# A change to a kernel

A Trainium2 kernel in raw Bass. Each change is traced through the code before it is run; then its result is given, and at the end why.

## The inputs

From the reference program:

~~~python
D_MODEL = 1024
BATCH = 1
SEQ = 1024
DEPTH = 2
GRID_W = 64
CTX_LEN = 256
ATT_HEADS = 8
ATT_KV_HEADS = 2
ATT_HEAD_DIM = 64
ATT_WIDTH = ATT_HEADS * ATT_HEAD_DIM
KV_WIDTH = ATT_KV_HEADS * ATT_HEAD_DIM
WINDOW = 128
BLOCK = 128
ROPE_BASE = 10000.0
M_HEADS = 4
M_HEAD_DIM = 128
M_WIDTH = M_HEADS * M_HEAD_DIM
CONV_K = 5
CHUNK = 128
N_DIR = 2
MIX_WIDTH = ATT_WIDTH + M_WIDTH
EPS = 1e-6
SPLIT_SIZES = (ATT_WIDTH, KV_WIDTH, KV_WIDTH, ATT_WIDTH, M_WIDTH, M_WIDTH, M_WIDTH, M_WIDTH, M_WIDTH, N_DIR * M_HEADS, N_DIR * M_HEADS)
IN_COLS = 2 * ATT_WIDTH + 2 * KV_WIDTH + 5 * M_WIDTH + 2 * N_DIR * M_HEADS
DEPTH_2 = 1
MIX_WIDTH_2 = D_MODEL
N_MIXERS = 4
GROUP_WIDTH = MIX_WIDTH_2 // N_MIXERS
ATT_HEADS_2 = 4
ATT_VDIM = GROUP_WIDTH // ATT_HEADS_2
ATT_QK = ATT_VDIM // 2
Q_BLOCK = 128
CONV_WIDTH = 31
CONV_GROUPS = 4
FNET_GROUPS = 4
SGU_CHUNK = 128
SGU_GROUPS = 4
D_FF = 4 * D_MODEL
A_COLS = 3 * GROUP_WIDTH
B_COLS = 2 * GROUP_WIDTH
C_COLS = GROUP_WIDTH
def setup_inputs(seed=0):
    out = dict(first_inputs(seed))
    for name, value in second_inputs(seed + 1).items():
        if name != "x":
            out[name + "_2"] = value
    return out
def setup_inputs(seed=0):
    import zlib
    import numpy as np
    out = dict(_drawn_inputs(seed))
    spreads = {}
    factors = {'norm_g': 4.315, 'conv_b': 24.695, 'sink': 8.0, 'head_g': 5.747}
    for name, (base, spread) in spreads.items():
        noise = np.random.default_rng([zlib.crc32(name.encode()), seed]).standard_normal(out[name].shape)
        drawn = base * np.exp(spread * noise) if base else spread * noise
        out[name] = __import__('jax').numpy.asarray(drawn.astype(out[name].dtype))
    for name, factor in factors.items():
        out[name] = (out[name] * factor).astype(out[name].dtype)
    return out
~~~

## The kernel

This version passes the check below. Parts that the changes do not touch are left out, as marked.

~~~python
from contextlib import ExitStack
import numpy as np
import concourse.bass as bass
from concourse import mybir
F32 = mybir.dt.float32
BF16 = mybir.dt.bfloat16
F16 = mybir.dt.float16
F32R = mybir.dt.float32r
ACT = mybir.ActivationFunctionType
ALU = mybir.AluOpType
AX_X = mybir.AxisListType.X
P = 128
D_MODEL = 1024
KT = D_MODEL // P
SEQ, CTX = 1024, 256
NX, NC = SEQ // P, CTX // P
NTOK = SEQ + CTX
NTILE = NX + NC
DEPTH = 2
HEADS, KV, DH = 8, 2, 64
MH, MD = 4, 128
# ... lines 22 to 50 left out
def host_constants():
# ... lines 52 to 58 left out
    sel_hl = np.zeros((100, 2 * MH, P), f)
# ... lines 60 to 86 left out
    rows = np.concatenate([-side * (pos - P * tile), side + 0 * pos], 0)
# ... lines 88 to 108 left out
    rows, four = np.arange(P)[:, None, None], np.arange(4)[None, :, None]
# ... lines 110 to 121 left out
def host_layout(inputs):
    f = np.float32
    def rows(w):
# ... lines 125 to 151 left out
    cut = np.cumsum((HEADS * DH, KV * DH, KV * DH, HEADS * DH, MW, MW, MW, MW, MW, 2 * MH, 2 * MH))
# ... lines 153 to 189 left out
def build(nc, A, out):
    with ExitStack() as ctx:
# ... lines 192 to 227 left out
        XH, XL, V_TM, TW, TS = 0, 10240, 20480, 22016, 38400
        QT, KR, CST, ROWS, TRIG, ROPE, ACC = 26112, 31232, 33920, 36504, 39064, 41112, 42904
# ... lines 230 to 235 left out
        def part(at, *shape):
            n = int(np.prod(shape))
            assert at + n <= ARENA, (at, shape)
            return shaped(arena[:, at:at + n], shape)
        def rounded(name, at, *shape):
            n = int(np.prod(shape))
            assert at + n <= ARENA, (at, shape)
            return shaped(nc.alloc_sbuf_tensor_at(f"{name}_sb", [P, n], F32R, offset=arena_at + 4 * at)[:, :], shape)
# ... lines 244 to 249 left out
        v_tm = part(V_TM, NTILE + 2, P)
        ada_first = ([part(XL + 2048 * u, 2 * D_MODEL) for u in range(4)], [part(TW + at, D_MODEL) for at in (3072, 7168)],
                     small[:, 1024:2048].rearrange("p (n m) -> p n m", n=2), part(XL + 9216, 512))
        ada_late = [part(ROWS + 2048 + 2048 * u, 2 * D_MODEL) for u in range(2)]
        ada_next = (ada_late, [w[:, 0:D_MODEL] for w in ada_late], part(CST + 2432, 2, 512), part(CST + 1920, 512))
        tm_raw = [apart(f"tm_raw{b}", TW + 8192 * (b % 2), KT, n) for b, n in enumerate(TM_WIDTH)]
        tm_lo = [rounded(f"tm_lo{b}", TW + 8192 * (b % 2), KT, n) for b, n in enumerate(TM_WIDTH)]
        tm_hi = [rounded(f"tm_hi{b}", TW + 8192 * (b % 2) + 4096, KT, n) for b, n in enumerate(TM_WIDTH)]
# ... lines 258 to 264 left out
        ft_lo = [rounded(f"ft_lo{u}", TW + 2048 * u, KT, P) for u in range(2)]
        ft_hi = [rounded(f"ft_hi{u}", TW + 2048 * u + 1024, KT, P) for u in range(2)]
        q_t = part(QT, 4, NTILE, P)
        q_flat = part(QT, 4, NTOK)
        k_raw = part(KR, P + KV * NTOK)
        cst = [part(CST + 1292 * u, 1292) for u in range(2)]
        cos_t, sin_t = part(TRIG, SEQ), part(TRIG + 1024, SEQ)
        rope_a = [part(ROPE + 1024 * u, SEQ) for u in range(2)]
        rope_b = [part(ROPE + 2048 + 1024 * u, SEQ) for u in range(2)]
# ... lines 274 to 280 stand in the diff
        prob_t = [[part(XL + 3776 + NKEY * (2 * u + g), NKEY // P, P) for g in range(KV)] for u in range(2)]
        q_hl = [[rounded(f"q_hl{u}{g}", at + 512 * g, 4, P) for g in range(KV)] for u, at in enumerate((ACC + 6552, XH + 7424))]
        az_st = [part(XH + 8704 + 512 * u, 4, P) for u in range(2)]
        k_hi = rounded("k1_hi", ACC + 3864, P + KV * NTOK)
        k_lo = rounded("k1_lo", KR, P + KV * NTOK)
# ... lines 286 to 290 left out
        dec_y = [part(XL + 6152 + 512 * d, MH, P) for d in range(2)]
        p_t = [part(XL + 7176 + 512 * d, MH, P) for d in range(2)]
# ... lines 293 to 298 stand in the diff
        att_hi = [rounded(f"att_hi{t}", ROWS + 2560 + 512 * t, 4, P) for t in range(2)]
        att_lo = [rounded(f"att_lo{t}", ROWS + 3584 + 512 * t, 4, P) for t in range(2)]
        mix_hi = [rounded(f"mix_hi{u}", XL + 5120 + 1024 * u, KT, P) for u in range(2)]
        mix_lo = [rounded(f"mix_lo{u}", XL + 7168 + 1024 * u, KT, P) for u in range(2)]
# ... lines 303 to 312 left out
        gate_x, gate_c, final_g = part(ACC, D_MODEL), part(ACC + 1024, D_MODEL), part(ACC + 1024, D_MODEL)
        sq_junk = part(CST + 1408, MW)
        sq_last = part(ROWS, D_MODEL)
        ps = ctx.enter_context(nc.psum_tensor("ps", [P, 8, 512], F32))
# ... lines 317 to 319 left out
        xp_hi, xp_lo = rounded("xp_hi", XNT, KT, SEQ), rounded("xp_lo", YT, KT, SEQ)
# ... lines 321 to 404 left out
        def dram(name, shape):
            return nc.dram_tensor(f"{name}_dram", shape, F32).ap()
        z_dram = [dram(f"z_{l}", [NTILE, P, MW]) for l in range(DEPTH)]
        o_dram = [dram(f"o_{l}", [NTILE, P, MW]) for l in range(DEPTH)]
# ... lines 409 to 414 stand in the diff
            return NTILE if l < DEPTH - 1 else NX
        nt_sq, nt_ms, nt_rs, nt_xs, nt_tr, nt_ev_first, nt_ev_second, nt_mod, nt_hi, nt_lo = [nc.alloc_semaphore(name=n) for n in (
# ... lines 417 to 429 left out
        def first_block_layer(l, block, sems):
# ... lines 431 to 438 left out
            def sem_per_layer(name):
                return {l: sem(name)}
# ... lines 441 to 452 left out
            ada_after = ada_sems("after", 2) if l < DEPTH - 1 else None
# ... lines 454 to 458 left out
            pads = sem_per_layer("pads")
            ft_w, ft_w_hi, ft_w_lo = sem_per_slot("ft_w"), sem("ft_w_hi"), sem("ft_w_lo")
            mqk_out = [sem(f"mqk_out{u}") for u in range(2)]
            m_ld = [[sem(f"m_ld{d}{u}") for u in range(2)] for d in range(2)]
            ft_trig, ft_mm, ft_ev, ft_rope_a, ft_rope, ft_conv, ft_silu = [sem_per_layer(n) for n in (
                "ft_trig", "ft_mm", "ft_ev", "ft_rope_a", "ft_rope", "ft_conv", "ft_silu")]
            ft_sin, ft_swap = sem_per_layer("ft_sin"), sem_per_slot("ft_swap")
            ft_az_st = sem_per_slot("ft_az_st")
            ft_chain = {l: Chain(sem("ft_chain"))}
            g_abs, g_ln, g_rows, g_exp, g_tr, g_cols = [sem_per_layer(n) for n in (
# ... lines 469 to 471 left out
            a_mask = sem_per_layer("a_mask")
            a_az = sem_per_slot("a_az")
            a_q, a_s, a_nm, a_e, a_t, a_t_act, a_t_dve, a_pv = [sem_per_layer(n) for n in (
                "a_q", "a_s", "a_nm", "a_e", "a_t", "a_t_act", "a_t_dve", "a_pv")]
            a_sink, a_sink_e, a_inv, a_spread, a_gated, a_out = [sem_per_layer(n) for n in (
                "a_sink", "a_sink_e", "a_inv", "a_spread", "a_gated", "a_out")]
            a_inv_out, a_inv_in = sem("a_inv_out"), sem("a_inv_in")
# ... lines 479 to 486 stand in the diff
            p_w, p_fg = sem_per_layer("p_w"), sem_per_layer("p_fg") if l == DEPTH - 1 else None
            p_x, p_o, p_z = [sem_per_slot(n) for n in ("p_x", "p_o", "p_z")]
            p_store = stored if l < DEPTH - 1 else [into_second[f"p_store{u}"] for u in range(2)]
            p_sig, p_hg, p_sq, p_ms, p_rs, p_hn, p_hz, p_tr, p_ev, p_lo, p_att, p_mm, p_gated, p_new = [sem_per_layer(n) for n in (
# ... lines 491 to 494 left out
            def query_blocks(body):
                nt = layer_tiles(l)
# ... lines 497 to 500 left out
            def tm_products():
                made = []
                for b in range(4):
                    for t in range(NTILE if b >= 2 else layer_tiles(l)):
# ... lines 505 to 511 left out
            def mlstm_steps(step, ctx_outputs):
                for j in range(NTILE):
                    tiles = (NX + j, NTILE - 1 - j) if j < NC else (j - NC, NX - 1 - (j - NC))
                    after = None if j == NTILE - 1 else NX + j + 1 if j < NC - 1 else j + 1 - NC
# ... lines 516 to 522 stand in the diff
                    for view, name in CONSTS:
                        sp.dma_start(view, A[name]).then_inc(const_ld, 16)
                def load_main(of, s, bufs, k):
# ... lines 526 to 528 left out
                    sp.dma_start(bufs[k % n], A["w_ada"][of, k][:, 0:2 * D_MODEL]).then_inc(s["ld"][k % n], 16)
                def load_gate(of, s, bufs, k):
                    sp.wait_ge(s["use"], KT + max(0, k - 1))
                    sp.dma_start(bufs[k % 2], A["w_ada"][of, k][:, 2 * D_MODEL:]).then_inc(s["ld"][k % 2], 16)
# ... lines 533 to 536 left out
                def load_first_tm(of, n):
                    at = slice(2 * n, 2 * n + 2)
                    sp.dma_start(tm_raw[0][:, at, :], A["w_tm0"][of][:, at, :]).then_inc(tm_w0[n], 16)
                def modulation():
                    if l == 0:
                        for t in range(3):
                            load_x(l, t)
                        sp.dma_start(ada_first[2], A["b_ada"][l]).then_inc(ada_own["b_ld"], 16)
# ... lines 545 to 551 left out
                def norm_tm(l):
# ... lines 553 to 556 left out
                    sp.dma_start(tm_raw[1], A["w_tm1"][l]).then_inc(tm_w[1], 16)
# ... lines 558 to 568 left out
                    for i, (b, t) in enumerate(made):
                        if t == 0 and b in (1, 2):
                            sp.wait_ge(tm_mm, i)
                            sp.dma_start(tm_raw[b + 1], A[f"w_tm{b + 1}"][l]).then_inc(tm_w[b + 1], 16)
                        if l == 0 and b == 1 and t < KT:
                            load_gate(l, ada_own, ada_first[1], t)
                        if t == 0 and b == 3:
                            sp.wait_ge(tm_mm, i)
                            for n in (1, 2):
                                sp.dma_start(ft_raw[n % 2], A["w_ft"][l, n - 1]).then_inc(ft_w[l][n % 2], 16)
# ... lines 579 to 587 left out
                def ft(l):
                    sp.wait_ge(nt_tr, tile_no(l, NTILE))
                    sp.dma_start(cos_t, A["cos"]).then_inc(ft_trig[l], 16)
                    sp.dma_start(sin_t, A["sin"]).then_inc(ft_trig[l], 16)
                    sp.dma_start(wmask, A["wmask"].bitcast(BF16).rearrange("p b e k -> p b (e k)")).then_inc(a_mask[l], 16)
                    for n in range(3, F_TILES):
                        sp.wait_ge(ft_mm[l], n - 1)
                        sp.dma_start(ft_raw[n % 2], A["w_ft"][l, n - 1]).then_inc(ft_w[l][n % 2], 16)
                        if n - 2 < N_K + 5:
                            swap_halves(l, n - 2)
                def attention(l):
                    nt = layer_tiles(l)
                    for u in range(2):
                        sp.wait_ge(ft_az_st[l][u], 16 * 2)
                    def load_az(b, u):
                        sp.dma_start(az_st[u], az_dram[l][:, :, b, :].rearrange("j p n -> p j n")).then_inc(a_az[l][u], 16)
                    load_az(0, 0)
# ... lines 605 to 610 stand in the diff
                        if b > 0:
                            sp.wait_ge(a_inv_in, 32 * b)
# ... lines 613 to 617 left out
                        for g in range(KV):
                            row = inv_dram[l][b, g:HEADS:KV].unsqueeze(0).to_broadcast([DH, 4, P])
# ... lines 620 to 623 left out
                def mlstm(l):
                    nt = layer_tiles(l)
                    for u in range(4):
# ... lines 627 to 632 stand in the diff
                                sp.wait_ge(m_del[l], 2 * (j - 2) + d + 1)
# ... lines 634 to 639 stand in the diff
                    mlstm_steps(step, nt > NX)
                def output(l):
                    nt = layer_tiles(l)
                    if l == DEPTH - 1:
# ... lines 644 to 650 stand in the diff
                    def load_in(t, u):
                        sp.dma_start(x_in[u], x_dram[l][t]).then_inc(p_x[l][u], 16)
# ... lines 653 to 656 left out
                        sp.wait_ge(p_hz[l], t + 1)
                        load(t + 2, u)
                    for t in range(2):
                        load(t, t)
                        load_in(t, t)
                    if l < DEPTH - 1:
                        sp.dma_start(ada_next[2], A["b_ada"][l + 1]).then_inc(ada_after["b_ld"], 16)
                        sp.wait_ge(p_first, 1)
                        for k in range(2):
                            load_main(l + 1, ada_after, ada_next[0], k)
                    next_loads(0, 0)
                    next_loads(1, 1)
                    for t in range(nt):
# ... lines 670 to 694 left out
                        if l == DEPTH - 1 and t == 2:
                            sp.wait_ge(p_first, 1)
                            sp.dma_start(uv_raw, A["w_uv2"]).then_inc(next_ld, 16)
                            sp.dma_start(g_row, A["norm1_g"]).then_inc(next_ld, 16)
# ... lines 699 to 712 left out
            def _(pe):
# ... lines 714 to 829 left out
                def attention(l):
                    pe.wait_ge(a_mask[l], 16)
                    pe.wait_ge(ft_ev[l], F_TILES - 1)
                    def scores(s, b, u, h, n_win):
                        j, g = h // 2, h % 2
                        if j == 0:
                            pe.wait_ge(a_q[l], 2 * b + g + 1)
# ... lines 837 to 878 left out
                    def query_block(b, u, n_win, next_win):
                        s0 = b * HEADS
                        later = not isinstance(b, int) or b > 0
                        for h in range(HEADS):
# ... lines 883 to 885 left out
                            elif next_win is not None:
                                scores(s0 + h + 2, b + 1, 1 - u, h + 2 - HEADS, next_win)
                            if h == 1 and later:
                                values(b - 1, 3, 0 if isinstance(b, int) and b > NX else WIN)
# ... lines 890 to 900 left out
                    last = layer_tiles(l) - 1
                    values(last, 3, WIN if last < NX else 0)
                    spread_inverse(last, last % 2)
                def mlstm(l):
# ... lines 905 to 930 stand in the diff
                            mm = pe.transpose(ps[:, 3, h * P:(h + 1) * P], st[:, MH + h, :], ident[:, :])
                        mm.then_inc(m_k[l], 1)
                    def scores(n, d):
                        c = n - 2 * (NTILE - nt)
                        if not isinstance(c, int) or c > 0:
                            pe.wait_ge(m_p[l], c)
                        for h in range(MH):
                            st = qk_ring[d][n // 2 % 2]
                            mm = pe.matmul(ps[:, 0, h * P:(h + 1) * P], st[:, MH + h, :], st[:, h, :], start=True, stop=True)
                        mm.then_inc(m_s[l], 1)
                    def back(n, d, tile, outputs):
                        mv = mv_ring[d][n // 2 % 2]
                        if outputs:
                            c = n - 2 * (NTILE - nt)
                            pe.wait_ge(m_p[l], c + 1)
                            pe.wait_ge(m_qs[l], c + 1)
                            if not isinstance(c, int) or c > 0:
                                pe.wait_ge(m_h[l], c)
                            if not isinstance(n, int) or n >= 2:
                                pe.wait_ge(m_c[l], n - 1)
# ... lines 951 to 954 left out
                            mm.then_inc(m_num[l], 1)
                        pe.wait_ge(m_kw[l], n + 1)
                        if not isinstance(n, int) or n > 0:
                            pe.wait_ge(m_c[l], n)
# ... lines 959 to 961 left out
                        mm.then_inc(m_del[l], 1)
# ... lines 963 to 974 left out
                def output(l):
# ... lines 976 to 1035 left out
                    pe.wait_ge(m_h[l], 2 * nt)
                    pe.wait_ge(m_c[l], 2 * NTILE)
# ... lines 1038 to 1064 left out
            def _(dve):
# ... lines 1066 to 1075 left out
                def rows_of(s, of, rows, bias, bank):
                    dve.wait_ge(s["b_ld"], 16)
                    dve.wait_ge(s["use"], KT)
                    dve.tensor_tensor(rows, ps[:, bank, :], bias[:, 0, :], ALU.add).then_inc(s["row"], 1)
                def columns_of(s, of, bank):
# ... lines 1081 to 1086 left out
                    dve.scalar_tensor_tensor(out=mod_scale[:, :, :], in0=mod[:, :, KT:2 * KT], scalar=1.0,
                                             in1=norm_g[:, of, :].unsqueeze(1).to_broadcast([P, 2, KT]), op0=ALU.add, op1=ALU.mult).then_inc(s["mod"], 1)
# ... lines 1089 to 1111 left out
                def low_piece(n):
                    at = slice(2 * n, 2 * n + 2)
                    dve.wait_ge(tm_w_hi, n + 1)
                    dve.tensor_tensor(tm_lo[0][:, at, :], tm_raw[0][:, at, :], tm_hi[0][:, at, :].bitcast(F32), ALU.subtract).then_inc(tm_w_lo, 1)
                def low_tm(b):
                    dve.wait_ge(tm_w_hi, b + 4)
                    dve.tensor_tensor(tm_lo[b], tm_raw[b], tm_hi[b].bitcast(F32), ALU.subtract).then_inc(tm_w_lo, 1)
# ... lines 1119 to 1203 left out
                def low_ft(n):
                    u = n % 2
                    dve.wait_ge(ft_w_hi, n)
                    dve.tensor_tensor(ft_lo[u], ft_raw[u], ft_hi[u].bitcast(F32), ALU.subtract).then_inc(ft_w_lo, 1)
# ... lines 1208 to 1265 left out
                def rows(g):
                    return slice(g * DH, (g + 1) * DH)
                def split_keys(l, g):
# ... lines 1269 to 1271 left out
                    dve.tensor_tensor(k_lo[other, at], k_raw[own, at], k_hi[own, at].bitcast(F32), ALU.subtract).then_inc(a_kl[l], 1)
                    dve.wait_ge(a_kl[l], g + 1)
                    dve.tensor_tensor(k_lo[own, at], k_raw[own, at], k_hi[own, at].bitcast(F32), ALU.subtract).then_inc(a_k[l], 1)
# ... lines 1275 to 1337 left out
                def attention(l):
# ... lines 1339 to 1354 left out
                    def gate_out(b, u):
                        dve.wait_ge(a_pv[l], 4 * b + 4)
                        dve.wait_ge(a_az[l][u], (8 * (b - u) if not isinstance(b, int) else 16 * (b // 2)) + 16)
# ... lines 1358 to 1365 left out
                    def query_block(b, u, n_win, next_win):
                        s0 = HEADS * b
                        later = not isinstance(b, int) or b > 0
                        for h in range(HEADS):
# ... lines 1370 to 1377 left out
                            elif next_win is not None:
# ... lines 1379 to 1381 left out
                                dve.tensor_tensor(sink_e[:, u, :], neg_max[:, u, :], sink[:, l, :], ALU.add).then_inc(a_sink[l], 1)
                            if h == 0 and later:
# ... lines 1384 to 1394 stand in the diff
                    last = layer_tiles(l) - 1
                    invert(last, last % 2)
                    gate_out(last, last % 2)
                    divide(last)
                def mlstm(l):
                    nt = layer_tiles(l)
# ... lines 1401 to 1406 left out
                    dve.memset(c_state, 0.0).then_inc(m_init[l], 1)
                    def before(n, d, tile):
                        c = n - 2 * (NTILE - nt)
                        dve.wait_ge(m_m[l], c + 1)
                        if not isinstance(c, int) or c >= 2:
                            dve.wait_ge(m_d[l], c - 1)
                        a_col = cols[:, 0].rearrange("p t r -> p (t r)")
                        for h in range(MH):
                            ins = dve.scalar_tensor_tensor(out=dec_y[d][:, h, :], in0=ps[:, 1, h * P:(h + 1) * P],
# ... lines 1416 to 1427 stand in the diff
                        dve.wait_ge(m_d[l], c + 1)
                        dve.tensor_tensor(p_t[d], ps[:, 0, :].rearrange("p (h t) -> p h t", h=MH), dec_y[d], ALU.mult)\
                            .then_inc(m_p[l], 1)
                    def denominators(n, d, tile):
                        c = n - 2 * (NTILE - nt)
                        ch.start(3 * c)
                        dve.wait_ge(m_num[l], c + 1)
# ... lines 1435 to 1440 left out
                    def after(n, d, tile, outputs):
                        if outputs:
                            denominators(n, d, tile)
                        dve.wait_ge(m_del[l], n + 1)
                        dec = decay_b[:, :, :].rearrange("p n j -> p (n j)")
                        for h in range(MH):
                            c_h = c_state[:, d * MH + h, :]
                            ins = dve.scalar_tensor_tensor(out=c_h, in0=c_h, scalar=dec[:, bass.ds((d * MH + h) * NTILE + tile, 1)],
                                                           in1=ps[:, 6 + h // 2, (MD + 1) * (h % 2):(MD + 1) * (h % 2 + 1)],
                                                           op0=ALU.mult, op1=ALU.add)
                        ins.then_inc(m_c[l], 1)
# ... lines 1452 to 1463 left out
                def output(l):
# ... lines 1465 to 1477 left out
                    def residual(t, u, gate):
                        dve.wait_ge(gt_ev, 1 if t < NX else 2)
                        dve.wait_ge(p_mm[l], t + 1)
                        if not isinstance(t, int) or t > 0:
# ... lines 1482 to 1484 left out
                        dve.wait_ge(p_x[l][u], (8 * (t - u) if not isinstance(t, int) else 16 * (t // 2)) + 16)
                        if not isinstance(t, int) or t >= 2:
                            dve.wait_ge(p_store[u], 8 * (t - u) if not isinstance(t, int) else 16 * (t // 2))
                        dve.tensor_tensor(x_new[l][u], gated, x_in[u], ALU.add).then_inc(p_new[l], 1)
                        if l == DEPTH - 1:
                            if t == nt - 1:
                                dve.wait_ge(into_second["uv_high"], 1)
                                dve.tensor_tensor(uv_lo[:, 0:2, :], uv_raw[:, 0:2, :], uv_hi[:, 0:2, :].bitcast(F32), ALU.subtract)\
# ... lines 1493 to 1495 left out
                            if t == nt - 1:
                                dve.wait_ge(into_second["ev_act"], 1)
                                for half in range(2):
                                    at = slice(4 * half, 4 * half + 4)
                                    ins = dve.tensor_tensor(xp_lo[:, at, 0:P], ps[:, half, :].rearrange("p (k q) -> p k q", k=4),
                                                            xp_hi[:, at, 0:P].bitcast(F32), ALU.subtract)
                                ins.then_inc(into_second["ev_dve"], 1)
                            dve.wait_ge(f_rs, t + 1)
                            dve.scalar_tensor_tensor(out=x_new[l][u], in0=x_new[l][u], scalar=stat[:, 2, 4:5], in1=final_g,
                                                     op0=ALU.mult, op1=ALU.mult).then_inc(f_x, 1)
                    def mix_low(t, u):
                        dve.wait_ge(p_ev[l], t + 1)
                        for j in range(MH):
                            ins = dve.scalar_tensor_tensor(out=mix_lo[u][:, 4 + j, :], in0=ps[:, 4 + u, j * P:(j + 1) * P],
                                                           scalar=head_g[:, l, j:j + 1], in1=mix_hi[u][:, 4 + j, :].bitcast(F32),
                                                           op0=ALU.mult, op1=ALU.subtract)
                        ins.then_inc(p_lo[l], 1)
                    def scale_lead():
# ... lines 1514 to 1518 left out
                        for n in range(2):
                            c = 5 + n
                            dve.wait_ge(into_second["rs"], n + 1)
                            dve.scalar_tensor_tensor(out=nx_lead[n], in0=(x_first, x_res[:, 1, :])[n], scalar=stat[:, 2, c:c + 1], in1=g_row,
                                                     op0=ALU.mult, op1=ALU.mult).then_inc(into_second["xs"], 1)
                    if l == DEPTH - 1:
                        dve.wait_ge(p_fg[l], 16)
                    dve.wait_ge(m_sum, nt)
                    for t in range(2):
                        heads_norm(t, t % 2)
                    mix_low(0, 0)
                    heads_norm(2, 0)
                    mix_low(1, 1)
# ... lines 1532 to 1558 left out
            def _(act):
# ... lines 1560 to 1655 left out
                def ft(l):
# ... lines 1657 to 1659 left out
                    act.activation(row_b, ps_flat[64:100, 0:NTOK], ACT.Copy).then_inc(ft_ev[l], 1)
# ... lines 1661 to 1679 left out
                    act.activation(row_i, row_w, ACT.Ln, bias=1.0).then_inc(g_ln[l], 1)
# ... lines 1681 to 1694 left out
                    def gate_exponentials():
                        act.wait_ge(g_rows[l], 1)
                        act.activation(row_w, row_w, ACT.Exp, bias=k_scale[0:36, :]).then_inc(g_exp[l], 1)
                        act.activation(row_i, row_i, ACT.Exp).then_inc(g_exp[l], 1)
# ... lines 1699 to 1756 left out
                def mlstm(l):
                    nt = layer_tiles(l)
                    def weigh_keys(n, d, tile):
                        act.wait_ge(m_k[l], n + 1)
                        if not isinstance(n, int) or n >= 2:
                            act.wait_ge(m_del[l], n - 1)
# ... lines 1763 to 1766 left out
                        ins.then_inc(m_kw[l], 1)
                    def decays(n, d):
                        c = n - 2 * (NTILE - nt)
                        act.wait_ge(m_y[l], c + 1)
                        act.activation(dec_y[d], dec_y[d], ACT.Exp, scale=-1.0, bias=k_scale[:, :]).then_inc(m_d[l], 1)
                    def divide(n, d, tile):
# ... lines 1773 to 1782 left out
                        ins.then_inc(m_h[l], 1)
# ... lines 1784 to 1800 left out
                    act.wait_ge(m_init[l], 1)
                    ahead(0, 0, NX, nt > NX)
                    mlstm_steps(step, nt > NX)
                def output(l):
                    nt = layer_tiles(l)
                    def gate(t, u):
                        act.wait_ge(p_o[l][u], (8 * (t - u) if not isinstance(t, int) else 16 * (t // 2)) + 16)
# ... lines 1808 to 1848 left out
                    act.wait_ge(m_del[l], 2 * NTILE)
# ... lines 1850 to 1898 left out
            def _(pool):
# ... lines 1900 to 1920 left out
                def attention(l):
                    def split_queries(b):
                        for g in range(KV):
                            if b >= 2:
                                pool.wait_ge(a_s[l], HEADS * (b - 2) + 7 + g)
                            if b + g > 0:
                                pool.wait_ge(a_q[l], 2 * b + g)
# ... lines 1928 to 1930 left out
                            pool.tensor_tensor(q[other, :, :], q_t[own, :, b, :], q[own, :, :].bitcast(F32), ALU.subtract).then_inc(a_q[l], 1)
# ... lines 1932 to 1936 left out
                    def divide(b):
                        pool.wait_ge(a_q[l], 2 * min(b + 3, layer_tiles(l)))
                        pool.wait_ge(a_gated[l], b + 1)
                        pool.wait_ge(a_inv_in, 32 * b + 32)
                        pool.tensor_tensor(att_t[:, :, b, :], att_t[:, :, b, :], inv_st[b % 2], ALU.mult).then_inc(a_out[l], 1)
                        pool.wait_ge(a_out[l], b + 1)
# ... lines 1943 to 1963 stand in the diff
                    pool.tensor_copy(hi, att_t[:, :, t, :]).then_inc(p_att[l], 1)
                    pool.wait_ge(p_att[l], 2 * t + 1)
                    pool.tensor_tensor(lo, att_t[:, :, t, :], hi.bitcast(F32), ALU.subtract).then_inc(p_att[l], 1)
# ... lines 1967 to 1975 stand in the diff
                    def join(n, d, tile):
# ... lines 1977 to 1987 stand in the diff
                    pool.wait_ge(m_del[l], 2 * NTILE)
                    def heads(t, u):
# ... lines 1990 to 1992 left out
                        pool.wait_ge(p_z[l][u], (8 * (t - u) if not isinstance(t, int) else 16 * (t // 2)) + 16)
                        if not isinstance(t, int) or t >= 2:
# ... lines 1995 to 2023 left out
        def second_block(number, block, sems):
# ... lines 2025 to 2088 left out
            def _(sp):
                def load_x(t):
                    sp.dma_start(x_res[:, t, :], x_dram[DEPTH][t]).then_inc(x_ld[t], 16)
                def load_ft(n):
# ... lines 2093 to 2096 left out
                    sp.dma_start(f2_raw[n % 2], A["w_ft2"][n]).then_inc(f2_ld[n % 2], 16)
# ... lines 2098 to 2104 left out
                for view, name in CONST2:
                    sp.dma_start(view, A[name]).then_inc(const2, 16)
                sp.wait_ge(uv_mm, NX)
                sp.dma_start(v_raw, A["w_v2"]).then_inc(v_ld, 16)
                sp.dma_start(k_base[TERMS:ROWS2, :], A["alibi_k"]).then_inc(kb_ld, 16)
# ... lines 2110 to 2112 left out
                sp.dma_start(rep_raw, A["rep"]).then_inc(rep_ld, 16)
# ... lines 2114 to 2116 left out
                sp.dma_start(dft_s, A["dft_s"]).then_inc(tab_ld, 16)
                for m in range(2):
                    sp.wait_ge(d_s[m], 4 * NX)
                sp.dma_start(wo_raw[0], A["w_out2"][0]).then_inc(wo_ld[0], 16)
                sp.wait_ge(d_t, 8 * NX)
                sp.dma_start(wo_raw[1], A["w_out2"][1]).then_inc(wo_ld[1], 16)
                for t in range(NX):
                    load_x(t)
                def load_up(g, u):
                    sp.dma_start(w_up[u], A["w_up"][g]).then_inc(up_ld[u], 16)
                def load_down(g):
                    sp.dma_start(w_down, A["w_down"][g]).then_inc(dn_ld, 16)
# ... lines 2129 to 2135 left out
                sp.dma_start(g2_row, A["norm2_g"]).then_inc(g2_ld, 16)
# ... lines 2137 to 2147 left out
                sp.dma_start(w_last, A["w_down"][GROUPS - 1]).then_inc(last_ld, 16)
                sp.wait_ge(dn_mm, 16 * (GROUPS - 1))
                sp.dma_start(final_g2, A["final_g2"]).then_inc(fg_ld, 16)
# ... lines 2151 to 2157 left out
            def _(pe):
# ... lines 2159 to 2177 left out
                def tm_terms(to, t, k, w_hi, w_lo):
                    rows = slice(t * P, (t + 1) * P)
# ... lines 2180 to 2233 left out
                def repeat_keys(n):
                    rows, pair = slice(32 * (n % 4), 32 * (n % 4) + 32), (2, 3, 2, 3, 2, 3, 1, 0)[n]
# ... lines 2236 to 2248 left out
                def attention():
# ... lines 2250 to 2282 left out
                    def query_block(b, u):
                        last, first = b == NX - 1, b == 0
# ... lines 2285 to 2397 left out
                def output():
                    def product(t, u):
                        rows = slice(t * P, (t + 1) * P)
# ... lines 2401 to 2416 left out
                def mlp():
# ... lines 2418 to 2445 left out
                    def down(g, u, hi=w_down_hi, lo=w_down_lo):
                        pe.wait_ge(dn_lo, g + 1)
                        pe.wait_ge(h_low, FT * g + FT)
                        for t in range(NX):
                            for c in range(2):
# ... lines 2451 to 2453 left out
                                at, cols, rows = ps[:, 4 + (2 * t + c) % 4, :], slice(512 * c, 512 * (c + 1)), slice(t * P, (t + 1) * P)
# ... lines 2455 to 2475 left out
            def _(dve):
# ... lines 2477 to 2498 left out
                def low_rows(n, hi, lo, t):
                    s, u, cols = norm_sems[n], t % 2, slice(t * P, (t + 1) * P)
                    dve.wait_ge(s["ev_act"], t + 1)
                    for half in range(2):
                        at = slice(4 * half, 4 * half + 4)
                        ins = dve.tensor_tensor(lo[:, at, cols], ps[:, 2 * u + half, :].rearrange("p (k q) -> p k q", k=4),
                                                hi[:, at, cols].bitcast(F32), ALU.subtract)
                    ins.then_inc(s["ev_dve"], 1)
# ... lines 2507 to 2768 left out
            def _(act):
# ... lines 2770 to 2884 left out
                def attention():
# ... lines 2886 to 2899 left out
                    def attended(b):
                        act.wait_ge(d_pv, 2 * b + 2)
                        act.activation(y_t[:, 0:2, b * P:(b + 1) * P], ps[:, 6, 0:2 * P].rearrange("p (j q) -> p j q", j=2), ACT.Copy).then_inc(d_y, 1)
# ... lines 2903 to 3076 left out
~~~

## The check

Each version is built for the chip and then run in the instruction-level simulator with its race detector on. The run must end, and the outputs must be finite and agree with the reference within bounds. A version can fail by a data race, a semaphore race, a deadlock, NaN or inf, wrong values, a read of memory that it has not written, or a refusal by the build. The simulator fills memory that was never written with NaN and refuses most reads of bytes that still belong to an earlier tile.

## Change 1, to the kernel above

~~~diff
--- before.py
+++ after.py
@@ -274,7 +274,7 @@
         row_a, row_b, row_m, row_i, row_w = [arena[0:36, ROWS + NTOK * n:ROWS + NTOK * (n + 1)] for n in range(5)]
         acc = part(ACC, 1292)
         mqk_st = [part(ACC + 1292 + NTOK * u, NTOK) for u in range(2)]
-        row_hl = [rounded(f"row_hl{n}", ROWS + NTOK * n, NTOK) for n in range(2)]
+        row_hl = rounded("row_hl", ROWS, NTOK)
         sel_raw, sel_hl = part(ROWS + 4 * NTOK, 2 * MH, P), rounded("sel_hl", ROWS + 4 * NTOK, 2 * MH, P)
         att_t = part(XH, 4, NTILE, P)
         prob = [part(XH + 5120 + NKEY * u, NKEY) for u in range(2)]
@@ -293,6 +293,7 @@
         q_w = [part(XL + 8200 + 512 * d, MH, P) for d in range(2)]
         k_w = [part(XL + 9224 + 512 * d, MH, P) for d in range(2)]
         qk_ring = [[part(TW + 2048 * d + 1024 * u, 2 * MH, P) for u in range(2)] for d in range(2)]
+        q_row = [[part(42656 + 1024 * d + 512 * u, MH, P) for u in range(2)] for d in range(2)]
         mv_ring = [[part(CST + 384 + 1032 * d + 516 * u, MH, MD + 1) for u in range(2)] for d in range(2)]
         w_out, w_out_lo = apart("w_out_raw", QT, KT, D_MODEL), rounded("w_out_lo", QT, KT, D_MODEL)
         w_out_hi = [rounded(f"w_out_hi{n}", at, 4, D_MODEL) for n, at in enumerate((XL, ACC + 2048))]
@@ -409,6 +410,7 @@
         mv_dram = [dram(f"mv_{l}", [NTILE, P, MH, MD]) for l in range(DEPTH)]
         mqk_dram = [dram(f"mqk_{l}", [NTILE, P, 2 * MH, P]) for l in range(DEPTH)]
         inv_dram = [dram(f"inv_{l}", [NTILE, HEADS, P]) for l in range(DEPTH)]
+        rows_dram = [dram(f"rows_{l}", [2, MH, NTOK]) for l in range(DEPTH)]
         az_dram = [dram(f"az_{l}", [4, P, NTILE, P]) for l in range(DEPTH)]
         x_dram = [A["xall"]] + [dram(f"x_{l + 1}", [NTILE, P, D_MODEL]) for l in range(DEPTH)]
         def layer_tiles(l):
@@ -479,8 +481,8 @@
             by_dma = min(NX, layer_tiles(l) - 1)
             a_qh, a_kh, a_kl, a_k, a_t2 = [sem_per_layer(n) for n in ("a_qh", "a_kh", "a_kl", "a_k", "a_t2")]
             a_chain, a_fin = {l: Chain(sem("a_chain"))}, {l: Chain(sem("a_fin"))}
-            m_s, m_k, m_m, m_w, m_y, m_d, m_kw, m_qs, m_p, m_num, m_del, m_c, m_h, m_init = [sem_per_layer(n) for n in (
-                "m_s", "m_k", "m_m", "m_w", "m_y", "m_d", "m_kw", "m_qs", "m_p", "m_num", "m_del", "m_c", "m_h", "m_init")]
+            m_s, m_k, m_m, m_rows_out, m_y, m_d, m_kw, m_qs, m_p, m_num, m_del, m_c, m_h, m_init = [sem_per_layer(n) for n in (
+                "m_s", "m_k", "m_m", "m_rows_out", "m_y", "m_d", "m_kw", "m_qs", "m_p", "m_num", "m_del", "m_c", "m_h", "m_init")]
             m_chain = {l: Chain(sem("m_chain"))}
             m_inv = sem_per_layer("m_inv")
             m_sel_ld, m_zero, m_high, m_rows = sem("m_sel_ld"), sem("m_zero"), sem("m_high"), sem("m_rows")
@@ -516,7 +518,10 @@
                     step(j, tiles, ctx_outputs or j >= NC, after, ctx_outputs or j >= NC - 1)
             def second_visit(j):
                 return j == NC - 1 or j >= NC + NX // 2
-            HIGH_AT = {3: (0,), 4: (1, 2), 5: (3,), 6: (4, 5), 7: (6,), 8: (7,)}
+            HIGH_AT = {3: (0, 1), 4: (2, 3), 5: (4, 5), 6: (6,), 7: (7,)}
+            def state_ld(j):
+                with_outputs = [i for i in range(j % 2, j + 1, 2) if layer_tiles(l) > NX or i >= NC]
+                return 32 * (j // 2 + 1) + 16 * len(with_outputs)
             @block.sync
             def _(sp):
                 if l == 0:
@@ -605,6 +610,8 @@
                     load_az(1, 1)
                     sp.wait_ge(g_cols[l], 4)
                     sp.dma_start(sel_raw[0:100, :, :], A["sel_hl"]).then_inc(m_sel_ld, 16)
+                    for d in range(2):
+                        sp.dma_start(rows_dram[l][d], row_i[32 * d:32 * d + MH, :]).then_inc(m_rows_out[l], 16)
                     for b in range(by_dma):
                         u = b % 2
                         sp.wait_ge(a_inv[l], b + 1)
@@ -627,6 +634,7 @@
                         sp.wait_ge(tm_out[u], 16 * ((TM_ALL - u + 3) // 4))
                     for u in range(2):
                         sp.wait_ge(mqk_out[u], 16 * 4)
+                    sp.wait_ge(m_rows_out[l], 32)
                     def step(j, tiles, outputs, next_tile, next_outputs):
                         for d in range(2):
                             if j >= 2:
@@ -634,6 +642,9 @@
                             first = 0 if outputs else MH
                             sp.dma_start(qk_ring[d][j % 2][:, first:, :], mqk_dram[l][tiles[d], :, first:, :]).then_inc(m_ld[d][j % 2], 16)
                             sp.dma_start(mv_ring[d][j % 2][:, :, 0:MD], mv_dram[l][tiles[d]]).then_inc(m_ld[d][j % 2], 16)
+                            if outputs:
+                                rows = rows_dram[l][d, :, tiles[d] * P:(tiles[d] + 1) * P].unsqueeze(0).to_broadcast([P, MH, P])
+                                sp.dma_start(q_row[d][j % 2], rows).then_inc(m_ld[d][j % 2], 16)
                         if j == 1:
                             sp.wait_ge(a_out[l], nt)
                             sp.dma_start(w_out, A["w_out"][l]).then_inc(p_w[l], 16)
@@ -644,7 +655,7 @@
                         sp.dma_start(final_g, A["final_g"]).then_inc(p_fg[l], 16)
                     sp.wait_ge(m_h[l], 2 * nt)
                     sp.wait_ge(m_del[l], 2 * NTILE)
-                    sp.wait_ge(m_w[l], 2 * nt)
+                    sp.wait_ge(m_qs[l], 2 * nt)
                     def load(t, u):
                         sp.dma_start(o_in[u], o_dram[l][t]).then_inc(p_o[l][u], 16)
                         sp.dma_start(z_in[u], z_dram[l][t]).then_inc(p_z[l][u], 16)
@@ -905,26 +916,20 @@
                     nt = layer_tiles(l)
                     pe.wait_ge(a_out[l], nt)
                     pe.wait_ge(m_init[l], 1)
-                    pe.wait_ge(m_high, 3)
-                    pe.wait_ge(m_rows, 2)
+                    pe.wait_ge(m_high, 2)
+                    pe.wait_ge(m_rows, 1)
                     def front(n, d, tile, outputs):
                         st = qk_ring[d][n // 2 % 2]
-                        pe.wait_ge(m_ld[d][n // 2 % 2], 32 * (n // 4) + 32)
+                        pe.wait_ge(m_ld[d][n // 2 % 2], state_ld(n // 2))
                         if outputs:
                             c = n - 2 * (NTILE - nt)
                             first = isinstance(c, int) and c == 0
                             if not first:
                                 pe.wait_ge(m_y[l], c)
                             for h in range(MH):
-                                mm = pe.matmul(ps[:, 1, h * P:(h + 1) * P], sel_hl[0:100, d * MH + h, :], row_hl[0][0:100, bass.ts(tile, P)],
+                                mm = pe.matmul(ps[:, 1, h * P:(h + 1) * P], sel_hl[0:100, d * MH + h, :], row_hl[0:100, bass.ts(tile, P)],
                                                start=True, stop=True)
                             mm.then_inc(m_m[l], 1)
-                            if not first:
-                                pe.wait_ge(m_qs[l], c)
-                            for h in range(MH):
-                                mm = pe.matmul(ps[:, 2, h * P:(h + 1) * P], sel_hl[0:100, d * MH + h, :], row_hl[1][0:100, bass.ts(tile, P)],
-                                               start=True, stop=True)
-                            mm.then_inc(m_w[l], 1)
                         if not isinstance(n, int) or n > 0:
                             pe.wait_ge(m_kw[l], n)
                         for h in range(MH):
@@ -1384,11 +1389,11 @@
                                 invert(b - 1, 1 - u)
                             if h == 4 and b > by_dma:
                                 divide(b - 1)
-                            if isinstance(b, int) and b == NX - 1 and h in (4, 5):
-                                low_rows(h - 4)
-                    def low_rows(n):
-                        dve.wait_ge(m_high, n + 1)
-                        dve.tensor_tensor(row_hl[n][64:100, :], (row_m, row_i)[n], row_hl[n][0:36, :].bitcast(F32), ALU.subtract).then_inc(m_rows, 1)
+                            if b == NX - 1 and h == 4:
+                                low_rows()
+                    def low_rows():
+                        dve.wait_ge(m_high, 1)
+                        dve.tensor_tensor(row_hl[64:100, :], row_m, row_hl[0:36, :].bitcast(F32), ALU.subtract).then_inc(m_rows, 1)
                     head_max(0, 0, 0, WIN)
                     head_max(1, 0, 1, WIN)
                     query_blocks(query_block)
@@ -1416,12 +1421,6 @@
                                                            scalar=a_col[:, bass.ds(tile * 36 + 32 * d + h, 1)], in1=tri[:, d, :],
                                                            op0=ALU.subtract, op1=ALU.max)
                         ins.then_inc(m_y[l], 1)
-                        dve.wait_ge(m_w[l], c + 1)
-                        if not isinstance(c, int) or c >= 2:
-                            dve.wait_ge(m_num[l], c - 1)
-                        st = qk_ring[d][n // 2 % 2]
-                        dve.tensor_tensor(q_w[d], ps[:, 2, :].rearrange("p (h t) -> p h t", h=MH), st[:, 0:MH, :], ALU.mult)\
-                            .then_inc(m_qs[l], 1)
                     def weigh(n, d):
                         c = n - 2 * (NTILE - nt)
                         dve.wait_ge(m_s[l], c + 1)
@@ -1943,21 +1942,19 @@
                     for b in range(2, layer_tiles(l)):
                         split_queries(b)
                         divide(b - 2)
-                        n = b // 2 - 1
-                        if b > 6:
-                            continue
-                        pool.wait_ge(a_q[l], 2 * b + 2)
+                        if b in (2, 3, 6):
+                            pool.wait_ge(a_q[l], 2 * b + 2)
+                        if b == 2:
+                            zeros = v_tm[32:64, 0:1, :].to_broadcast([32, NTILE, P])
+                            pool.tensor_copy(row_hl[32:64, :].rearrange("p (t n) -> p t n", n=P), zeros).then_inc(m_zero, 1)
+                            pool.wait_ge(m_zero, 1)
+                        if b == 3:
+                            pool.tensor_copy(row_hl[0:36, :], row_m).then_inc(m_high, 1)
+                            pool.wait_ge(m_high, 1)
                         if b == 6:
                             pool.wait_ge(m_sel_ld, 16)
                             pool.tensor_copy(sel_hl[0:100, :, :], sel_raw[0:100, :, :]).then_inc(m_high, 1)
-                            pool.wait_ge(m_high, 3)
-                        elif b % 2 == 0:
-                            zeros = v_tm[32:64, 0:1, :].to_broadcast([32, NTILE, P])
-                            pool.tensor_copy(row_hl[n][32:64, :].rearrange("p (t n) -> p t n", n=P), zeros).then_inc(m_zero, 1)
-                            pool.wait_ge(m_zero, n + 1)
-                        else:
-                            pool.tensor_copy(row_hl[n][0:36, :], (row_m, row_i)[n]).then_inc(m_high, 1)
-                            pool.wait_ge(m_high, n + 1)
+                            pool.wait_ge(m_high, 2)
                     for b in range(layer_tiles(l) - 2, by_dma):
                         divide(b)
                 def attended(t, hi, lo):
@@ -1967,9 +1964,18 @@
                 def mlstm(l):
                     nt = layer_tiles(l)
                     pool.wait_ge(a_out[l], nt)
-                    pool.wait_ge(m_rows, 2)
-                    for t in range(2):
-                        attended(t, att_hi[t], att_lo[t])
+                    pool.wait_ge(m_rows, 1)
+                    pool.wait_ge(m_rows_out[l], 32)
+                    pool.wait_ge(m_init[l], 1)
+                    def weigh_queries(n, d, outputs):
+                        if not outputs:
+                            return
+                        c = n - 2 * (NTILE - nt)
+                        slot = n // 2 % 2
+                        pool.wait_ge(m_ld[d][slot], state_ld(n // 2))
+                        if c >= 2:
+                            pool.wait_ge(m_num[l], c - 1)
+                        pool.tensor_tensor(q_w[d], q_row[d][slot], qk_ring[d][slot][:, 0:MH, :], ALU.mult).then_inc(m_qs[l], 1)
                     def low_out(k):
                         pool.wait_ge(w_high, k + 1)
                         pool.tensor_tensor(w_out_lo[:, k, :], w_out[:, k, :], w_out_hi[k // 4][:, k % 4, :].bitcast(F32), ALU.subtract).then_inc(w_low, 1)
@@ -1977,11 +1983,18 @@
                         pool.wait_ge(m_h[l], n - 2 * (NTILE - nt) + 1)
                         pool.tensor_tensor(h_acc[:, tile, :], h_acc[:, tile, :], h_tmp[d], ALU.add).then_inc(m_sum, 1)
                     def step(j, tiles, outputs, next_tile, next_outputs):
+                        weigh_queries(2 * j + 1, 1, outputs)
+                        if j == 0:
+                            for t in range(2):
+                                attended(t, att_hi[t], att_lo[t])
+                        if next_tile is not None:
+                            weigh_queries(2 * j + 2, 0, next_outputs)
                         if outputs and second_visit(j):
                             for d in range(2):
                                 join(2 * j + d, d, tiles[d])
                         for k in HIGH_AT.get(j, ()):
                             low_out(k)
+                    weigh_queries(0, 0, nt > NX)
                     mlstm_steps(step, nt > NX)
                 def output(l):
                     nt = layer_tiles(l)
~~~

### Trace

1. The hunks, in order.
- `row_hl` becomes one F32R view at ROWS instead of two.
- `q_row[d][u]` is new: `part(42656 + 1024 * d + 512 * u, MH, P)`.
- `rows_dram[l]`, DRAM [2, MH, NTOK], is new.
- Semaphore `m_w` gives way to `m_rows_out`.
- `HIGH_AT` is re-dealt; `state_ld(j)` is new.
- SP attention stores `row_i` to `rows_dram`. SP mlstm waits for 32 and loads `q_row` under `m_ld`. SP output waits `m_qs` instead of `m_w`.
- PE: waits are `m_high` 2, `m_rows` 1 and `state_ld`; the bank 2 matmuls go.
- DVE: a single `low_rows()`; the `q_w` product goes.
- Pool: setup at b = 2, 3, 6; `weigh_queries` forms `q_w` and increments `m_qs`; `attended` moves into step 0.

2. Row setup. Pool at b = 2 copies zeros to `row_hl[32:64]` and waits `m_zero` 1. At b = 3 it copies `row_m` to `row_hl[0:36]`, giving `m_high` 1. At b = 6 `sel_hl` takes it to 2. DVE at b = 7, h = 4 waits `m_high` 1 and writes `row_hl[64:100]`, giving `m_rows` 1. PE waits 2 and 1, then reads rows 0:100. Rows 0:36, 36:64 and 64:100 are all written under the new name. The zeros and the copy overlap at 32:36, and the wait on `m_zero` orders them. The counts agree.

3. DRAM rows. Two stores of `row_i[32 * d:32 * d + MH, :]` bring `m_rows_out` to 32, and SP waits 32 before the first broadcast read. Row 32d+h matches the `tile * 36 + 32 * d + h` that DVE uses for the columns. Could `att_lo` overwrite `row_i` too early? `row_i` begins at ROWS+3840 and `att_lo[0]` spans ROWS+3584 to 4096, so they overlap. Pool waits `m_rows_out` 32 before `attended`, which covers the store. The exponential that fills `row_i` is ordered before `g_cols` 4 only through left-out lines.

4. Load counts. Layer 0, j = 0: `qk`, `mv` and `q_row` give 48, and `state_ld(0)` = 32 + 16 = 48. Layer 1 (nt = 8): j = 0 gives 32. For j = 2, `with_outputs` is [2], so 64 + 16 = 80; actual 32 + 48 = 80. j = 9: odd i from 3 are 3, 5, 7, 9, so 160 + 64 = 224; actual 32 for j = 1 plus 4 × 48 = 224. The counts hold.

5. Ring reuse. Before load j >= 2, SP waits `m_del` >= 2(j-2)+d+1. PE `back` for that n waits `m_qs` >= c+1 when it has outputs, so Pool has finished its read of the slot. A reload of a slot is ordered after that slot's own reader.

6. `q_w` and deadlock. Pool issues weigh 0, then in step j weighs 2j+1 and 2j+2, then any joins. It also waits for `m_num` c-1 in weigh 2j+2, which is the `back` of n = 2j, whose `m_qs` wait asks for a value already given. It also waits for the j+1 loads, gated by `m_del` 2(j-1)+d+1, which are older steps. With layer 1, c = n-4, so n = 4 has c = 0 and skips the `m_num` wait. Joins and `low_out` come after both weighs, so the next step's first product is not withheld from PE. No cycle shows in the printed lines; the ScalarE use of `HIGH_AT` is left out.

7. Operand legality. The Pool product reads two SBUF tensors and writes SBUF, F32, [128, 4, 128]. The Trainium skill's PSUM page bars GpSimd from PSUM only; the old form read bank 2, and the new one reads `q_row`. That is legal. Removing the bank 2 matmuls removes the `m_w` waits in SP and DVE with them.

8. The bytes of `q_row`, in arena elements:
- [0][0] 42656–43168
- [0][1] 43168–43680
- [1][0] 43680–44192
- [1][1] 44192–44704

`sel_hl` starts at ROWS + 5120 = 41624 and has 1024, ending 42648, so it is clear. `row_w` spans 41624–42904 and is earlier work. `mqk_st[0]` is at 44196 on; SP waits `mqk_out` before loading. `w_out_hi[1]` starts at 44952, so it is clear. What else lives at ACC = 42904? `gate_x` is 42904–43928; `gate_c` and `final_g` are both `part(ACC + 1024, D_MODEL)`, 43928–44952.

9. Who writes `final_g`, and after what? In layer 1, SP `output` begins:
`if l == DEPTH - 1:` / `sp.dma_start(final_g, A["final_g"]).then_inc(p_fg[l], 16)`
and only then `sp.wait_ge(m_h[l], 2 * nt)`, `m_del` and `m_qs`. The printed numbering leaves no line between the `if` and the DMA. The load is therefore issued as soon as SP has issued the last mlstm loads. Before the change no printed mlstm buffer lay there; now `q_row[1][0]` (43928–44192 of it) and all of `q_row[1][1]` do.

10. The last trips by hand, layer 1. At j = 8 SP loads `q_row[1][0]`; at j = 9, d = 1 it waits `m_del` >= 2·7 + 1 + 1 = 16, loads `q_row[1][1]`, and then issues `final_g`. `m_del` 16 means n = 0..15 are done. Pool's read of `q_row[1][0]` is weigh n = 17 and of `q_row[1][1]` is weigh n = 19. Does either have to precede the issue? Weigh 17 is not implied by `m_del` 16. Weigh 19 cannot even start before `m_ld[1][1]` reaches 224, which includes the DMA issued just before `final_g`.

11. Does queue order save it? The Trainium skill's DMA page says two DMAs through the same engine and queue are not ordered in their writes, and that only a completion semaphore orders them. So the `q_row[1][1]` load and the `final_g` load both write 44192–44704 with no wait between. Pool's reads at n = 17 and n = 19 are likewise unordered against the `final_g` write. `p_fg` is waited by DVE later and holds back neither side. If `final_g` lands first, the gain row is also corrupted; if later, the queries are weighted by the gain.

12. Remaining places. `gate_x` and `gate_c` are overlapped by `q_row` too; the lines that write them (`gt_ev`) are left out, so they settle nothing. The new `m_qs` wait stands after the DMA and cannot guard it.

13. Weighing. Setup counts, `state_ld`, ring reuse and the engine order close. The one fault established from printed lines is the unguarded `final_g` DMA onto `q_row[1]` in the last layer, present on every schedule since no wait orders it. Wrong values could follow from the same overlap, but the race detector should meet the unordered accesses first. The forecast is a data race.

Verdict before the run: it fails with a data race (chance of passing: 5 in 100).

### Result

The version failed with a data race.

~~~text
RaceCondition: Single-core race (core 0)
WRITE(arena_sb) without proper synchronization with prior op WRITE(arena_sb) that updates m_ld10_1 to 224, but this WRITE only waited on m_ld10_1 >= 176 since its last clear or decrement (128 increments before that are not counted). Both are SDMA packets (numbered per (queue, engine) ring, over the whole run, in the order their producers registered them): prior is packets on HWDGE queue of SP (qSPDynamicHW) engines 0,1,2,3,4,5,6,7,8,9,10,11,12,13,14,15 (#495 on engine 0); current is packets on HWDGE queue of SP (qSPDynamicHW) engines 0,1,2,3,4,5,6,7,8,9,10,11,12,13,14,15 (#502 on engine 0): sa [cut]
Prior Instruction I-9526 :  SP DMACopy out=[dt.float32@arena_sb_set+43680:[[51880, 128], [128, 4], [1, 128]]] in=[dt.float32@rows_1_dram_set+5248:[[0, 128], [1280, 4], [1, 128]]] queue=qSPDynamicHW mode=Copy oob_is_err=True cce_op=AluOpType.bypass single_packet=False ant_dge_precooked=True  update:S[m_ld10_1]+=16
Current Instruction I-9535 :  SP DMACopy out=[dt.float32@arena_sb_set+43928:[[51880, 128], [1, 1024]]] in=[dt.float32@in_final_g_set:[[1024, 128], [1, 1024]]] queue=qSPDynamicHW mode=Copy oob_is_err=True cce_op=AluOpType.bypass single_packet=False ant_dge_precooked=True  update:S[p_fg_1]+=16
~~~

## Trying a fix

Steps 9 to 11 found it. I-9526 loads `q_row[1][0]` at 43680, taking `m_ld10_1` to 224; I-9535 loads `final_g` at 43928, having waited on only 176. The load of `final_g` must follow the `m_qs` wait, which covers the `q_row` loads and Pool's reads.

~~~diff
--- before.py
+++ after.py
@@ -652,9 +652,9 @@
                 def output(l):
                     nt = layer_tiles(l)
-                    if l == DEPTH - 1:
-                        sp.dma_start(final_g, A["final_g"]).then_inc(p_fg[l], 16)
                     sp.wait_ge(m_h[l], 2 * nt)
                     sp.wait_ge(m_del[l], 2 * NTILE)
                     sp.wait_ge(m_qs[l], 2 * nt)
+                    if l == DEPTH - 1:
+                        sp.dma_start(final_g, A["final_g"]).then_inc(p_fg[l], 16)
                     def load(t, u):
                         sp.dma_start(o_in[u], o_dram[l][t]).then_inc(p_o[l][u], 16)
~~~

`m_qs` at 2 * nt means Pool has finished n = 17 and 19, both after `m_ld` 224, so the loads and reads of both `q_row[1]` slots precede `final_g`. No wait cycle arises: the three counts come from mlstm work, while DVE waits `p_fg` only in `output`. The remaining risk is `gate_x` over `q_row`; PE's printed `m_h` wait likely orders its writer, and layer 0 ran without a report. Chance of passing: 90 in 100.

The patched version passed the check.

The pass confirms that the moved load no longer races; the patched version was not run on a chip. The patch cures the fault and gives up the load's overlap with the last state steps. "must follow the `m_qs` wait" is too strong: `m_del` at 2 * NTILE suffices, since PE's `back` waits for `m_qs` before each later `m_del`. The forecast's order for the writer of `gate_x` was a guess at left-out lines.

## Why change 1 failed

The deciding rule comes from the Trainium skill's DMA page: the same queue does not order the writes of two DMAs, and only a completion semaphore does. In the kernel before the change the load stood in the same place, safe because no printed mlstm buffer lay there. On a chip the load could overwrite queries' row weights or be overwritten itself; this was not run.

The trace in hindsight. Steps 9 to 11 decided it and hold: the load issued before the waits, `m_del` 16 proving only n up to 15, and no order between writes within a queue. Step 11 spelled out the `q_row[1][1]` write pair; the message showed the `q_row[1][0]` pair, whose bytes step 9 had included. The recounts in steps 4 and 8 hold as well.

The pass of the patched version settles, for the simulator, the doubts left in steps 3, 6 and 12: the order before `g_cols`, the unseen use of `HIGH_AT`, and the `gate_x` and `gate_c` overlap. Those rested on left-out lines. No second fault showed.

To carry over. When a change places a new DMA-filled ring in arena space that looks idle, list every buffer sharing those bytes and check that each later write into them is ordered, directly or through another wait, after the ring's last load and last reader, since the same DMA queue gives no order between writes.
